# A change to a kernel

A Trainium2 kernel in raw Bass. Each change is traced through the code before it is run; then its result is given, and at the end why.

## The inputs

From the reference program:

~~~python
D_MODEL = 1024
BATCH = 1
SEQ = 256
DEPTH = 2
D_MIX = D_MODEL
CONV_CH = D_MIX // 2
SGU_CH = D_MIX - CONV_CH
CONV_GROUPS = 8
SGU_HEADS = 4
SGU_HEAD_DIM = SGU_CH // SGU_HEADS
CONV_WIDTH = 31
CHUNK = 128
D_IN = 2 * CONV_CH + 2 * SGU_CH
D_FF = 2816
N_EXPERTS = 8
TOP_K = 2
N_DENSE = (DEPTH + 1) // 2
N_MOE = DEPTH // 2
EPS = 1e-6
DEPTH_2 = 1
N_META = 16
BLOCK = 128
PAD = BLOCK - N_META
HEAD_DIM = 64
SB_HEADS = 8
SB_WIDTH = SB_HEADS * HEAD_DIM
SWA_Q_HEADS = 16
SWA_KV_HEADS = 2
SWA_GROUP = SWA_Q_HEADS // SWA_KV_HEADS
SWA_WIDTH = SWA_Q_HEADS * HEAD_DIM
SWA_KV_WIDTH = SWA_KV_HEADS * HEAD_DIM
WINDOW = 128
ROPE_THETA = 10000.0
RMS_EPS = 1e-6
SPLITS = (SB_WIDTH, SB_WIDTH, SB_WIDTH, SWA_WIDTH, SWA_KV_WIDTH, SWA_KV_WIDTH, SB_WIDTH, SWA_WIDTH, D_MODEL, D_MODEL)
IN_COLS = sum(SPLITS)
_drawn_inputs = setup_inputs
def setup_inputs(seed=0):
    out = dict(first_inputs(seed))
    for name, value in second_inputs(seed + 1).items():
        if name != "x":
            out[name + "_2"] = value
    return out
def setup_inputs(seed=0):
    import zlib
    import numpy as np
    out = dict(_drawn_inputs(seed))
    spreads = {}
    factors = {'conv_nb': 3.478,
     'sgu_nb': 3.863,
     'norm_gain_2': 7.977,
     'attn_sinks_2': 8.0,
     'final_norm_gain_2': 2.707}
    for name, (base, spread) in spreads.items():
        noise = np.random.default_rng([zlib.crc32(name.encode()), seed]).standard_normal(out[name].shape)
        drawn = base * np.exp(spread * noise) if base else spread * noise
        out[name] = __import__('jax').numpy.asarray(drawn.astype(out[name].dtype))
    for name, factor in factors.items():
        out[name] = (out[name] * factor).astype(out[name].dtype)
    return out
~~~

## The kernel

This version passes the check below. Parts that the changes do not touch are left out, as marked.

~~~python
import numpy as np
import concourse.bass as bass
from concourse import mybir
F32 = mybir.dt.float32
F32R = mybir.dt.float32r
BF16 = mybir.dt.bfloat16
I32 = mybir.dt.int32
ALU = mybir.AluOpType
ACT = mybir.ActivationFunctionType
AX = mybir.AxisListType
P = 128
T = 256
NB = T // P
D = 1024
KT = D // P
# ... lines 16 to 22 left out
NE = 8
EPS = 1e-6
# ... lines 25 to 30 stand in the diff
GW = 704
TW = 352
LAYER_CHUNKS = MIX_CHUNKS + FFN_CHUNKS
MOE0 = LAYER_CHUNKS + MIX_CHUNKS
SLOTB = 2560
BCH_IN, BCH_SB, BCH_SW, BCH_OUT = 20, 2, 4, 4
Q2W = 320
META = 16
HD = 64
SBH, SWH, KVH = 8, 16, 2
SBW = SBH * HD
SWW = SWH * HD
KVW = KVH * HD
O_SBQ, O_SBK, O_SBV, O_SWQ = 0, 512, 1024, 1536
O_SWK, O_SWV, O_SBZ, O_SWZ = 2560, 2688, 2816, 3328
O_GSB, O_GSW = 4352, 5376
IN2 = 6400
QKV = O_SBZ
def constants():
# ... lines 50 to 63 left out
    before = (i[:, None] < i[None, :]).astype(float)
# ... lines 65 to 67 left out
    upto = -(i[:, None] >= i[None, :]).astype(float)
# ... lines 69 to 71 left out
    meta = np.full((P, P), NEG)
# ... lines 73 to 85 left out
def model_program(nc, a, out):
# ... lines 87 to 90 left out
    def place(name, shape, dt, cursor=None):
        cur = at if cursor is None else cursor
        t = nc.alloc_sbuf_tensor_at(name, list(shape), dt, offset=cur[0])
        cur[0] += nbytes(shape, dt)
        return t
    ring_at = at[0]
    raw = place("raw", [P, RAWS, SLOT], F32)
    high = place("high", [P, SPLITS, SLOT], F32R)
# ... lines 99 to 105 stand in the diff
    x = place("x", [P, NB, D], F32)
    xT_hi = place("xT_hi", [P, KT, T], F32R)
    xT_lo = place("xT_lo", [P, KT, T], F32R)
    gain = place("gain", [P, D], F32)
# ... lines 110 to 120 left out
    R0 = at[0]
    assert R0 + 56320 <= nc.sbuf_usable_end, (R0, nc.sbuf_usable_end)
    xn = nc.alloc_sbuf_tensor_at("xn", [P, NB, D], F32, offset=R0)
    cur = [R0 + 8192]
# ... lines 125 to 150 left out
    cur = [R0]
# ... lines 152 to 155 left out
    cur = [R0]
# ... lines 157 to 166 left out
    cur = [nc.sbuf_usable_end // 32 * 32 - 2112]
    croute = place("croute", [P, 2 * P + NE * NE + NE], F32, cur)
    before, ones = croute[:, 0:P], croute[:, P:2 * P]
# ... lines 170 to 175 left out
    cur = [R0 + 22528]
# ... lines 177 to 188 left out
    which = place("which", [P, 3, NE], F32, cur)
    planf = place("planf", [P, 4], F32, cur)
    dots = place("dots", [P, 3, 5, NE], F32, cur)
    assert cur[0] <= R0 + 22528 + 11264, cur
    meta_kv = place("meta_kv", [P, 1280], F32, spare)
# ... lines 194 to 204 stand in the diff
    sbkTm = place("sbkTm", [P, SBH // 2, 2, META], F32, cur)
    swkk = place("swkk", [P, NB, 2 * KVW], F32, cur)
    swkT = place("swkT", [P, KVH, T], F32, cur)
    swkTm = place("swkTm", [P, KVH, META], F32, cur)
# ... lines 209 to 217 left out
    work = cur[0]
    rtmp = place("rtmp", [P, (SWH + KVH) * HD], F32, [work])
    cur = [work]
    sb_a = place("sb_a", [P, 2, 3 * P], F32, cur)
    sb_m_ = place("sb_m", [P, 2, 3 * P], F32, cur)
# ... lines 223 to 227 left out
    sb_am = place("sb_am", [META, 2 * T], F32, left)
    sb_mm = place("sb_mm", [META, 2 * T], F32, left)
    sb_wm = place("sb_wm", [META, 2 * T], F32, left)
    assert left[0] <= ring_end, (left, ring_end)
    pt = place("pt", [P, 2, 4 * P], F32, [spare[0]])
    xm = place("xm", [META, D], F32, [R0 + 22528])
# ... lines 234 to 240 stand in the diff
    merged = qkv[:, :, O_SBK:O_SBK + D]
    ps = nc.alloc_psum_tensor("ps", [P, 8, 512], F32)
    TP = (4, 5)
    DOWN = (6, 7, 0, 1)
    def f(t):
        return t.bitcast(F32)
    def sem(name):
# ... lines 248 to 254 stand in the diff
    region_free = sem("region_free")
    small_landed, gain_b_landed = sem("small_landed"), sem("gain_b_landed")
# ... lines 257 to 323 left out
    def slot_view(ring, s, rows, width, kt=None):
        return ring[:, s, 0:rows * width].rearrange("p (t n) -> p t n", t=rows)
    def load(sp, c, src):
        if c >= RAWS:
            sp.wait_ge(lo_made, c - RAWS + 1)
        rows, width = src.shape[1], src.shape[2]
        sp.dma_start(slot_view(raw, c % RAWS, rows, width), src).then_inc(w_landed[c % RAWS], 16)
    def load_item(sp, i, j, src):
        sp.wait_ge(lo_made, chunk(i, j - RAWS + 1))
        rows, width = src.shape[1], src.shape[2]
        sp.dma_start(slot_view(raw, j % RAWS, rows, width), src).then_inc(w_landed[j % RAWS], 16)
    def make_high(act, c):
        act.wait_ge(w_landed[c % RAWS], 16 * (c // RAWS + 1))
        if c >= SPLITS:
            act.wait_ge(w_used, c - SPLITS + 1)
        n = words(c)
        nc.scalar.activation(high[:, c % SPLITS, 0:n], raw[:, c % RAWS, 0:n], ACT.Copy).then_inc(hi_made, 1)
    def make_high_item(act, i, j):
        act.wait_ge(w_landed[j % RAWS], 16 * (MOE0 // RAWS + j // RAWS + 1) + i * (16 * FFN_CHUNKS // RAWS))
        act.wait_ge(w_used, chunk(i, j - SPLITS + 1))
        n = words(chunk(0, j))
        nc.scalar.activation(high[:, j % SPLITS, 0:n], raw[:, j % RAWS, 0:n], ACT.Copy).then_inc(hi_made, 1)
# ... lines 346 to 356 left out
        for _ in range(count):
            nc.tensor.transpose(ps[:, bank, 0:P], ident, ident)
    def three(out, xh, xl, wh, wl, first, last):
        nc.tensor.matmul(out, xh, wh, start=first, stop=False)
        nc.tensor.matmul(out, xh, wl, start=False, stop=False)
        return nc.tensor.matmul(out, xl, wh, start=False, stop=last)
    def row_product(hT, lT, tiles, s, acc_of, blocks, first, last, rings=None, done=None):
        hr, lr = rings or (high, low)
        wh, wl = (slot_view(r, s, len(tiles), D) for r in (hr, lr))
# ... lines 366 to 382 left out
    BATCHES = ((0, 4), (4, 8), (8, 11), (11, 15), (15, 19), (19, 22))
# ... lines 384 to 389 left out
        return next(n for n, (lo, hi) in enumerate(BATCHES) if lo <= tile < hi)
    NORMS = 7
    xm_landed, meta_sum, meta_std, meta_made = sem("xm_landed"), sem("meta_sum"), sem("meta_std"), sem("meta_made")
    mt_zero, mt_filled, mt_hi_made, mt_lo_made = sem("mt_zero"), sem("mt_filled"), sem("mt_hi_made"), sem("mt_lo_made")
    masks_made = sem("masks_made")
    bz_read, meta_read = sem("bz_read"), sem("meta_read")
    rope_made, qk_filled, qk_made = sem("rope_made"), sem("qk_filled"), sem("qk_made")
    sbz_filled, sb_log_made, sb_m_made, sbs_filled, sb_w_made, sbo_filled, sbo_made = (
        sem("sbz_filled"), sem("sb_log_made"), sem("sb_m_made"), sem("sbs_filled"), sem("sb_w_made"),
        sem("sbo_filled"), sem("sbo_made"))
    sc_filled, max_made, prob_made, sink_made, den_made = (
# ... lines 401 to 407 stand in the diff
    ANG = 2 * P + P + 4 * P
    def angle(n, which):
        return csec[:, ANG + 2 * HD * n + HD * which:ANG + 2 * HD * n + HD * which + HD]
    def words_b(c):
        return KT * Q2W if c < BCH_IN else 2 * D
# ... lines 413 to 425 stand in the diff
        return 2 + 2 * b + half
    def second_loads(sp, n_items):
        sp.wait_ge(w_used, chunk(n_items, 0) - 4)
        sp.dma_start(xm[:, :], a["meta_tokens_2"]).then_inc(xm_landed, 16)
# ... lines 430 to 437 stand in the diff
                n = c - BCH_IN
# ... lines 439 to 445 stand in the diff
        sp.wait_ge(out_written, 32)
    def second_small_loads(pool):
# ... lines 448 to 450 left out
        pool.memset(sbkTm[:, :, :, :], 0.0).then_inc(mt_zero, 1)
# ... lines 452 to 457 left out
    def second_scalar(act, n_items, prepare, norm_std, xt_high):
        steps = [0]
        def step(ins):
            steps[0] += 1
            ins.then_inc(act_steps, 1)
            act.wait_ge(act_steps, steps[0])
        made = [0]
# ... lines 465 to 475 stand in the diff
        norm_std(4, 0)
        norm_std(4, 1)
        act.wait_ge(xm_landed, 16)
        nc.scalar.activation(xm_junk[:, :], xm[:, :], ACT.Square, accum_out=meta_s[:, 0:1]).then_inc(meta_sum, 1)
        act.wait_ge(meta_sum, 1)
        nc.scalar.activation(meta_s[:, 1:2], meta_s[:, 0:1], ACT.Sqrt, bias=eps[0:META, 0:1], scale=1.0 / D).then_inc(meta_std, 1)
# ... lines 482 to 487 left out
        nc.scalar.activation(mT_hi[:, :, 0:META], ps[:, 2, 0:KT * META].rearrange("p (t n) -> p t n", t=KT),
                             ACT.Copy).then_inc(mt_hi_made, 1)
        xt_high(4, 0)
        xt_high(4, 1)
        for q in range(9):
            high_upto(q + 2)
            act.wait_ge(bw_used, q + 1)
            w = min(Q2W, QKV - q * Q2W)
# ... lines 496 to 504 stand in the diff
            pair = bank.rearrange("p (t n) -> p t n", t=2)
            if n < 2:
                nc.scalar.activation(sbqT[:, 2 * n:2 * n + 2, :], pair, ACT.Copy, scale=HD ** -0.5).then_inc(qk_made, 1)
            elif n < 4:
                nc.scalar.activation(sbkT[:, 2 * n - 4:2 * n - 2, :], pair, ACT.Copy).then_inc(qk_made, 1)
            elif n == 4:
# ... lines 511 to 513 left out
                nc.scalar.activation(swkTm[:, :, :], bank[:, 4 * META:6 * META].rearrange("p (t n) -> p t n", t=2),
                                     ACT.Copy).then_inc(qk_made, 1)
            elif n == 5:
                nc.scalar.activation(swkT[:, :, :], pair, ACT.Copy).then_inc(qk_made, 1)
# ... lines 518 to 545 stand in the diff
            if w:
                act.wait_ge(pt_filled, 4 * w)
            for n in range(8):
                ins = nc.scalar.activation(prob[:, n, :], ps[:, sw_place(n)[0], sw_place(n)[1]:sw_place(n)[1] + T], ACT.Exp,
                                           bias=nmax[:, n:n + 1], accum_out=den[:, n:n + 1])
                ins.then_inc(prob_made, 1)
# ... lines 552 to 582 stand in the diff
                                         ACT.Copy).then_inc(ot_hi, 1)
        xt_high(5, 0)
        xt_high(5, 1)
        high_upto(23)
# ... lines 587 to 595 left out
    def second_vector(dve, n_items, step, norm_sum, norm_apply, xt_low):
        made = [0]
        def low_upto(c):
            while made[0] <= min(c, 29):
# ... lines 600 to 606 stand in the diff
        norm_sum(4)
        norm_apply(4, x, 0)
# ... lines 609 to 612 left out
        nc.vector.scalar_tensor_tensor(xm[:, :], xm[:, :], meta_s[:, 2:3], gain_b[0:META, :], ALU.mult, ALU.mult).then_inc(meta_made, 1)
# ... lines 614 to 619 left out
        nc.vector.tensor_tensor(mT_lo[:, :, 0:META], ps[:, 2, 0:KT * META].rearrange("p (t n) -> p t n", t=KT),
                                f(mT_hi[:, :, 0:META]), ALU.subtract).then_inc(mt_lo_made, 1)
        xt_low(4, 0)
        xt_low(4, 1)
        for q in range(9):
            low_upto(q + 2)
            if q in META_TILES:
                lo, hi, to = META_TILES[q]
# ... lines 628 to 634 stand in the diff
            s = src.rearrange("p (h d) -> p h d", h=heads)
            tmp = rtmp[0:rows, 0:heads * HD].rearrange("p (h d) -> p h d", h=heads)
# ... lines 637 to 643 left out
        step(nc.vector.tensor_copy(swkm[:, :].rearrange("p (g u d) -> p g u d", g=KVH, u=2),
                                   meta_kv[0:META, 1024:1152].rearrange("p (g o d) -> p g o d", g=KVH, o=1)
                                   .to_broadcast([META, KVH, 2, HD])))
        for b in range(NB):
            rotate(P, qkv[:, b, O_SWQ:O_SWV], SWH + KVH, b)
# ... lines 649 to 667 stand in the diff
            step(nc.vector.tensor_reduce(mx[:, :].rearrange("p (q r) -> p r q", r=2),
                                         ps[:, 0:4, :].rearrange("p (r a) (u n) -> p r (a u) n", r=2, u=2), AX.X, ALU.max))
            step(nc.vector.tensor_tensor(mx[:, :], mx[:, :], sinks[:, 8 * g:8 * g + 8], ALU.max))
            if w:
                dve.wait_ge(den_made, w)
            nc.vector.tensor_scalar(nmax[:, :], mx[:, :], -1.0, None, ALU.mult).then_inc(max_made, 1)
# ... lines 674 to 677 left out
            for fl in (1, 3):
                k = 4 * w + fl
                dve.wait_ge(pt_filled, k + 1)
                if k >= 2:
                    dve.wait_ge(pv_done, k - 1)
# ... lines 683 to 710 stand in the diff
                                            f(sbT_hi[:, 2 * m:2 * m + 2, :]), ALU.subtract).then_inc(ot_lo, 1)
        xt_low(5, 0)
        xt_low(5, 1)
        low_upto(23)
        for b in range(NB):
# ... lines 716 to 729 stand in the diff
        xt_low(6, 0)
        xt_low(6, 1)
        low_upto(29)
        def add_last(b):
            for half_ in range(2):
                part = x[:, b, half_ * 512:half_ * 512 + 512]
                if b == 0:
                    dve.wait_ge(acc_ready, 4)
                else:
                    dve.wait_ge(bw_used, BCH_IN + BCH_SB + BCH_SW + BCH_OUT)
                nc.vector.tensor_tensor(part, part, ps[:, DOWN[2 * b + half_], :], ALU.add).then_inc(x2_made, 1)
        add_last(0)
        norm_apply(6, xn, 0)
        add_last(1)
# ... lines 744 to 750 stand in the diff
        for k in range(KT):
            mm = nc.tensor.transpose(ps[:, 2, k * META:k * META + META], xm[:, k * P:k * P + P], ident[0:META, 0:META])
        mm.then_inc(mt_filled, 1)
        keep_warm(3, 16)
        norm_transposes(5, 4, 0)
# ... lines 756 to 789 stand in the diff
            if n >= 2:
                pe.wait_ge(qk_made, n - 1)
            bank = TP[n % 2]
# ... lines 793 to 798 left out
            else:
                for t in range(2):
                    for b in range(NB):
                        if n < 4:
                            first = (O_SBQ if n < 2 else O_SBK) + (2 * (n % 2) + t) * P
                            src = qkv[:, b, first:first + P]
                        elif n == 5:
                            src = swkk[:, b, t * P:t * P + P]
                        else:
                            first = O_SWQ + (2 * (n - 6) + t) * P
                            src = qkv[:, b, first:first + P]
                        mm = nc.tensor.transpose(ps[:, bank, (2 * t + b) * P:(2 * t + b + 1) * P], src, ident)
            mm.then_inc(qk_filled, 1)
        pe.wait_ge(qk_made, 10)
# ... lines 813 to 841 stand in the diff
            pe.wait_ge(sb_w_made, 2 * p + 2)
            for r in range(2):
                c = HD * (2 * p + r)
                v0, v1 = (qkv[:, b, O_SBV + c:O_SBV + c + HD] for b in range(NB))
                vm = meta_kv[0:META, 512 + c:512 + c + HD]
                o0, o1 = (ps[:, 6 + b, c:c + HD] for b in range(NB))
                nc.tensor.matmul(o0, sb_w[:, r, 0:P], v0, start=True, stop=False)
                nc.tensor.matmul(o0, sb_wm[:, r * T:r * T + P], vm, start=False, stop=True)
                nc.tensor.matmul(o1, sb_w[:, r, P:T], v0, start=True, stop=False)
                nc.tensor.matmul(o1, sb_w[:, r, T:3 * P], v1, start=False, stop=False)
# ... lines 852 to 863 stand in the diff
                pe.wait_ge(prob_made, 8 * w)
            else:
                pe.wait_ge(sb_w_made, 8)
            for n in range(8):
                bank, c = sw_place(n)
# ... lines 869 to 879 left out
        def pt_fill(w, fl):
# ... lines 881 to 885 left out
            pe.wait_ge(prob_made, 8 * w + 2 * fl + 2)
# ... lines 887 to 891 left out
        def sw_output(w, fl):
            b, g = w // 2, w % 2
# ... lines 894 to 907 stand in the diff
                else:
                    nc.tensor.matmul(o, pt[:, k % 2, 2 * n * P:2 * n * P + P], qkv[:, 0, vc:vc + HD], start=True, stop=False)
# ... lines 910 to 936 stand in the diff
        def branch(c, tiles, hT, lT, acc, first, last):
            pe.wait_ge(blo_made, c + 1)
            out_last = c == BCH_IN + BCH_SB + BCH_SW + BCH_OUT - 1
            mm = row_product(hT, lT, tiles, c % SPLITS, acc, NB, first, last, (highb, lowb), acc_ready if out_last else None)
# ... lines 941 to 948 stand in the diff
            branch(BCH_IN + BCH_SB + n, (2 * n, 2 * n + 1), xT_hi, xT_lo, merge_bank, n == 0, n == BCH_SW - 1)
        pe.wait_ge(merged_made, 8)
        big_transposes(lambda b, k: merged[:, b, k * P:k * P + P])
# ... lines 952 to 974 left out
    with nc.Block() as block:
        @block.sync
        def _(sp):
            for b in range(NB):
                sp.dma_start(x[:, b, :], a["x"][0, b * P:b * P + P, :]).then_inc(x_landed[b], 16)
            sp.dma_start(gain[:, :], a["norm_mix"][0:1, :].to_broadcast([P, D])).then_inc(gain_landed[0], 16)
            sp.dma_start(small[:, :], a["c_small"]).then_inc(small_landed, 16)
# ... lines 982 to 996 left out
            sp.wait_ge(routed, 1)
# ... lines 998 to 1005 left out
        def _(pool):
            def load_gain(n, src):
                pool.wait_ge(xn_made, 2 * n)
                pool.dma_start(gain[:, :], src.to_broadcast([P, D])).then_inc(gain_landed[1], 16)
# ... lines 1010 to 1019 left out
            def diagonals(l):
                pool.wait_ge(prep_made, 2 * l + 2)
                for k in range(TAPS):
# ... lines 1023 to 1025 left out
                    ins = pool.tensor_scalar(diag[:, k, :], ident, w, None, ALU.mult)
                ins.then_inc(diag_made, 1)
            def sgu_gain(l):
                for b in range(NB):
                    pool.wait_ge(vnorm_made, NB * SH * l + SH * (b + 1))
                    pool.tensor_tensor(v[:, b, :], v[:, b, :], sgu_g[:, :], ALU.mult).then_inc(vg_made, 1)
                    pool.wait_ge(vg_made, NB * l + b + 1)
                    pool.tensor_tensor(v[:, b, :], v[:, b, :], sgu_o[:, :], ALU.add).then_inc(vn_made, 1)
# ... lines 1034 to 1052 left out
        def _(act):
            made = [0]
            tables = [0]
            def high_upto(c):
                while made[0] <= c:
                    make_high(act, made[0])
                    made[0] += 1
# ... lines 1060 to 1077 left out
            def mixer(l):
# ... lines 1079 to 1096 left out
                for n in range(NB * SH):
                    act.wait_ge(vnorm_ready, l + 1)
                    b, hh = n // SH, n % SH
                    part = v[:, b, hh * P:hh * P + P]
# ... lines 1101 to 1122 left out
                for m in range(2):
                    act.wait_ge(yn_made, 2 * l + m + 1)
                    for t in (2 * m, 2 * m + 1):
                        ins = nc.scalar.activation(sq[:, t, :], yT[:, t, :], ACT.Silu, scale=cols[:, 8 + t:9 + t],
# ... lines 1127 to 1178 left out
            def item(i, mh, finish):
# ... lines 1180 to 1186 left out
                for j in range(3, FFN_CHUNKS + 2):
# ... lines 1188 to 1198 left out
                    if c in AFTER_T:
                        n = AFTER_T[c]
                        lo, hi = BATCHES[n]
# ... lines 1202 to 1228 left out
        def _(dve):
            made = [0]
            steps = [0]
            def low_upto(c):
                while made[0] <= c:
                    make_low(dve, made[0])
                    made[0] += 1
            def step(ins):
                steps[0] += 1
                ins.then_inc(dve_steps, 1)
                dve.wait_ge(dve_steps, steps[0])
# ... lines 1240 to 1258 left out
            def add_output(n, b):
                for half in range(2):
                    part = x[:, b, half * 512:half * 512 + 512]
# ... lines 1262 to 1276 left out
            def mixer(l):
# ... lines 1278 to 1294 left out
                def conv(first_tap, last_tap):
                    for k in range(first_tap, last_tap):
                        for n, t in enumerate(DVE_TILES, base + len(DVE_TILES) * k):
                            w = cols[:, 16 + TAPS * t + k:17 + TAPS * t + k]
                            src = cT[:, t, k:k + T]
                            if k == 0:
                                dve.wait_ge(ct_made, 2 * l + t // 2 + 1)
                                ins = nc.vector.tensor_scalar(yT[:, t, :], src, w, cols[:, 4 + t:5 + t], ALU.mult, ALU.add)
                            else:
                                dve.wait_ge(conv_step, n - len(DVE_TILES) + 1)
                                ins = nc.vector.scalar_tensor_tensor(yT[:, t, :], src, w, yT[:, t, :], ALU.mult, ALU.add)
# ... lines 1306 to 1324 left out
                for b in range(NB):
                    dve.wait_ge(sp_filled, 2 * l + b + 1)
                    dve.wait_ge(u_made, 2 * l + b + 1)
                    for hh in range(SH):
                        part = u[:, b, hh * P:hh * P + P]
# ... lines 1330 to 1784 left out
~~~

## The check

Each version is built for the chip and then run in the instruction-level simulator with its race detector on. The run must end, and the outputs must be finite and agree with the reference within bounds. A version can fail by a data race, a semaphore race, a deadlock, NaN or inf, wrong values, a read of memory that it has not written, or a refusal by the build. The simulator fills memory that was never written with NaN and refuses most reads of bytes that still belong to an earlier tile. The race detector takes semaphore waits and drains, with what follows from them, as order. Queue order serves between TensorE's matmuls and transposes, except in the row-tile case below; on another engine it does not order a compute instruction's write after an earlier compute instruction's read, whatever the distance. It also counts as data races, when nothing orders them, two engines on one PSUM bank and 32-partition quadrant, reads included; two matmuls from different row tiles of one tiling mode into one bank and quadrant; and two Pool instructions in which different Q7 cores both read or both write the same 16 partitions, the cores being counted from each operand's start partition. A wait on an engine's compute instruction covers its earlier compute instructions. Most reads of SBUF or PSUM bytes last written under another tensor's name are refused, padding included.

## Change 1, to the kernel above

~~~diff
--- before.py
+++ after.py
@@ -25,6 +25,7 @@
 ITEMS = NE + (2 * T) // (P + 1)
 NEG = -1e30
 RAWS, SPLITS = 4, 3
+RAWSB = 3
 SLOT = 3072
 MIX_CHUNKS = 12
 FFN_CHUNKS = 24
@@ -99,7 +100,7 @@
     low = place("low", [P, SPLITS, SLOT], F32R)
     ring_end = at[0]
     curb = [ring_at]
-    rawb = place("rawb", [P, RAWS, SLOTB], F32, curb)
+    rawb = place("rawb", [P, RAWSB, SLOTB], F32, curb)
     highb = place("highb", [P, SPLITS, SLOTB], F32R, curb)
     lowb = place("lowb", [P, SPLITS, SLOTB], F32R, curb)
     spare = curb
@@ -194,11 +195,12 @@
     mT_hi = place("mT_hi", [P, KT, P], F32R, spare)
     mT_lo = place("mT_lo", [P, KT, P], F32R, spare)
     swqT_at = [spare[0] - 8192]
+    z_sw = place("z_sw", [P, NB, SWW], F32, spare)
     assert spare[0] <= ring_end, (spare, ring_end)
     swqT = place("swqT", [P, SWH // 2, T], F32, swqT_at)
     cur = [R0]
     qkv = place("qkv", [P, NB, QKV], F32, cur)
-    sbz = place("sbz", [P, NB, Q2W], F32, cur)
+    z_sb = place("z_sb", [P, NB, SBW], F32, cur)
     gates_at = cur[0]
     sbqT = place("sbqT", [P, SBH // 2, T], F32, cur)
     sbkT = place("sbkT", [P, SBH // 2, T], F32, cur)
@@ -234,7 +236,7 @@
     gain_b = place("gain_b", [P, D], F32, [R0 + 22528 + 4096])
     xm_junk = place("xm_junk", [META, D], F32, [R0 + 33792])
     cur = [gates_at]
-    gsig = place("gsig", [P, NB, 2 * D], F32, cur)
+    gsig = place("gsig", [P, 2, NB, D], F32, cur)
     sbT_hi = place("sbT_hi", [P, SBW // P, T], F32R, cur)
     sbT_lo = place("sbT_lo", [P, SBW // P, T], F32R, cur)
     assert cur[0] <= nc.sbuf_usable_end
@@ -248,7 +250,7 @@
         return nc.alloc_semaphore(name)
     w_landed = [sem(f"w_landed{s}") for s in range(RAWS)]
     hi_made, lo_made, w_used = sem("hi_made"), sem("lo_made"), sem("w_used")
-    wb_landed = [sem(f"wb_landed{s}") for s in range(RAWS)]
+    wb_landed = [sem(f"wb_landed{s}") for s in range(RAWSB)]
     bhi_made, blo_made, bw_used = sem("bhi_made"), sem("blo_made"), sem("bw_used")
     x_landed = [sem(f"x_landed{b}") for b in range(NB)]
     gain_landed = [sem("gain0_landed"), sem("gain_landed")]
@@ -401,7 +403,7 @@
         sem("sc_filled"), sem("max_made"), sem("prob_made"), sem("sink_made"), sem("den_made"))
     pt_filled, pt_act, pt_dve, pv_done, swo_made = (
         sem("pt_filled"), sem("pt_act"), sem("pt_dve"), sem("pv_done"), sem("swo_made"))
-    zs_made, zmul_made, gs_made = sem("zs_made"), sem("zmul_made"), sem("gs_made")
+    block_ready, swz_made = sem("block_ready"), sem("swz_made")
     ot_filled, ot_hi, ot_lo = sem("ot_filled"), sem("ot_hi"), sem("ot_lo")
     merged_made, x2_made, out_written = sem("merged_made"), sem("x2_made"), sem("out_written")
     upto, minus_ones = csec[:, 0:P], csec[:, P:2 * P]
@@ -413,13 +415,18 @@
     META_TILES = {1: (192, 320, 0), 2: (0, 320, 128), 3: (0, 320, 448), 4: (0, 256, 768), 8: (0, 256, 1024)}
     META_ORDER = sorted(META_TILES)
     SBO, SWO = O_SBQ, O_SWQ
-    def gates_of(q):
+    def gate_pieces(q):
         out = []
-        for kind, start, width, to in (("z", O_SBZ, SBW, SBO), ("z", O_SWZ, SWW, SWO), ("g", O_GSB, 2 * D, 0)):
+        for func, start, width, target in ((ACT.Silu, O_SBZ, SBW, lambda b: z_sb[:, b, :]), (ACT.Silu, O_SWZ, SWW, lambda b: z_sw[:, b, :]),
+                                           (ACT.Sigmoid, O_GSB, D, lambda b: gsig[:, 0, b, :]),
+                                           (ACT.Sigmoid, O_GSB + D, D, lambda b: gsig[:, 1, b, :])):
             lo, hi = max(start, q * Q2W), min(start + width, (q + 1) * Q2W)
             if lo < hi:
-                out.append((kind, lo - q * Q2W, hi - q * Q2W, to + lo - start))
+                out.append((func, lo - q * Q2W, hi - q * Q2W, [target(b)[:, lo - start:hi - start] for b in range(NB)]))
         return out
+    SW_FIRST = 13
+    SB_BANKS = (2, 2, 0, 2)
+    SB_META = (4, 4, 5, 4)
     def sw_place(n):
         return 2 * (n % 2) + n // 4, (n // 2 % 2) * T
     def merge_bank(b, half):
@@ -430,8 +437,8 @@
         sp.dma_start(gain_b[:, :], a["norm_gain_2"][0:1, :].to_broadcast([P, D])).then_inc(gain_b_landed, 16)
         sp.wait_ge(lo_made, chunk(n_items, 0))
         for c in range(BCH_IN + BCH_SB + BCH_SW + BCH_OUT):
-            if c >= RAWS:
-                sp.wait_ge(blo_made, c - RAWS + 1)
+            if c >= RAWSB:
+                sp.wait_ge(blo_made, c - RAWSB + 1)
             if c < BCH_IN:
                 src = a["w_in_2"][0, :, c * Q2W:c * Q2W + Q2W].rearrange("(t p) n -> p t n", p=P)
             else:
@@ -439,7 +446,7 @@
                 w, n = ((a["w_branch_sb_2"], n) if n < BCH_SB else (a["w_branch_swa_2"], n - BCH_SB)
                         if n < BCH_SB + BCH_SW else (a["w_out_2"], n - BCH_SB - BCH_SW))
                 src = w[0, 2 * n * P:(2 * n + 2) * P, :].rearrange("(t p) n -> p t n", p=P)
-            sp.dma_start(slot_view(rawb, c % RAWS, src.shape[1], src.shape[2]), src).then_inc(wb_landed[c % RAWS], 16)
+            sp.dma_start(slot_view(rawb, c % RAWSB, src.shape[1], src.shape[2]), src).then_inc(wb_landed[c % RAWSB], 16)
         for b in range(NB):
             sp.wait_ge(xn_made, 2 * NORMS - 1 + b)
             sp.dma_start(out[0, b * P:b * P + P, :], xn[:, b, :]).then_inc(out_written, 16)
@@ -465,11 +472,11 @@
         def high_upto(c):
             while made[0] <= min(c, 29):
                 c1 = made[0]
-                act.wait_ge(wb_landed[c1 % RAWS], 16 * (c1 // RAWS + 1))
+                act.wait_ge(wb_landed[c1 % RAWSB], 16 * (c1 // RAWSB + 1))
                 if c1 >= SPLITS:
                     act.wait_ge(bw_used, c1 - SPLITS + 1)
                 n = words_b(c1)
-                nc.scalar.activation(highb[:, c1 % SPLITS, 0:n], rawb[:, c1 % RAWS, 0:n], ACT.Copy).then_inc(bhi_made, 1)
+                nc.scalar.activation(highb[:, c1 % SPLITS, 0:n], rawb[:, c1 % RAWSB, 0:n], ACT.Copy).then_inc(bhi_made, 1)
                 made[0] += 1
         prepare(ACT.Sqrt)
         act.wait_ge(tp_freed, fill_no(n_items, 4))
@@ -496,9 +503,19 @@
             for b in range(NB):
                 ins = nc.scalar.activation(qkv[:, b, q * Q2W:q * Q2W + w], ps[:, 2 * (q % 2) + b, 0:w], ACT.Copy)
                 if q == 8:
-                    nc.scalar.activation(sbz[:, b, 0:Q2W - w], ps[:, 2 * (q % 2) + b, w:Q2W], ACT.Silu).then_inc(zs_made, 1)
-                else:
-                    ins.then_inc(bz_read, 1)
+                    ins = nc.scalar.activation(z_sb[:, b, 0:Q2W - w], ps[:, 2 * (q % 2) + b, w:Q2W], ACT.Silu)
+                ins.then_inc(bz_read, 1)
+        def read_block(q, b, bank):
+            for func, lo, hi, targets in gate_pieces(q):
+                ins = nc.scalar.activation(targets[b], ps[:, bank, lo:hi], func)
+            ins.then_inc(bz_read, 1)
+        def read_tile(q):
+            act.wait_ge(bw_used, q + 1)
+            for b in range(NB):
+                read_block(q, b, 2 * (q % 2) + b)
+        for q in (9, 10):
+            high_upto(q + 2)
+            read_tile(q)
         for n in range(10):
             act.wait_ge(qk_filled, n + 1)
             bank = ps[:, TP[n % 2], :]
@@ -518,28 +535,38 @@
             else:
                 nc.scalar.activation(swqT[:, 2 * n - 12:2 * n - 10, :], pair, ACT.Copy, scale=HD ** -0.5).then_inc(qk_made, 1)
         def sb_log(p):
-            s = 3 * (p % 2)
+            s, meta = SB_BANKS[p], SB_META[p]
             act.wait_ge(sbz_filled, p + 1)
             if p:
                 act.wait_ge(sb_m_made, 2 * p)
             nc.scalar.activation(sb_a[:, :, :], ps[:, s:s + 2, 0:3 * P], ACT.Abs)
-            step(nc.scalar.activation(sb_am[:, :], ps[0:META, s + 2, :], ACT.Abs))
+            step(nc.scalar.activation(sb_am[:, :], ps[0:META, meta, :], ACT.Abs))
             nc.scalar.activation(sb_a[:, :, :], sb_a[:, :, :], ACT.Exp, scale=-1.0)
             step(nc.scalar.activation(sb_am[:, :], sb_am[:, :], ACT.Exp, scale=-1.0))
             nc.scalar.activation(sb_a[:, :, :], sb_a[:, :, :], ACT.Ln, bias=one[:, 0:1]).then_inc(sb_log_made, 1)
             nc.scalar.activation(sb_am[:, :], sb_am[:, :], ACT.Ln, bias=one[0:META, 0:1]).then_inc(sb_log_made, 1)
         def sb_weights(p):
-            s = 3 * (p % 2)
+            s, meta = SB_BANKS[p], SB_META[p]
             act.wait_ge(sbs_filled, p + 1)
             if p:
                 act.wait_ge(sbo_filled, p)
             nc.scalar.activation(sb_w[:, :, :], ps[:, s:s + 2, 0:3 * P], ACT.Exp).then_inc(sb_w_made, 1)
-            nc.scalar.activation(sb_wm[:, :], ps[0:META, s + 2, :], ACT.Exp).then_inc(sb_w_made, 1)
-        high_upto(11)
+            nc.scalar.activation(sb_wm[:, :], ps[0:META, meta, :], ACT.Exp).then_inc(sb_w_made, 1)
+        high_upto(13)
         sb_log(0)
-        for p in range(1, 4):
-            sb_log(p)
-            sb_weights(p - 1)
+        act.wait_ge(bw_used, 12)
+        for b in range(NB):
+            read_block(11, b, b)
+        sb_weights(0)
+        high_upto(14)
+        sb_log(1)
+        act.wait_ge(bw_used, 13)
+        for b in range(NB):
+            read_block(12, b, b)
+        sb_weights(1)
+        sb_log(2)
+        sb_log(3)
+        sb_weights(2)
         sb_weights(3)
         for w in range(4):
             act.wait_ge(max_made, 2 * w + 2)
@@ -552,31 +579,23 @@
             nc.scalar.activation(esink[:, :], esink[:, :], ACT.Exp).then_inc(sink_made, 1)
             for fl in (0, 2):
                 k = 4 * w + fl
+                if w < 3 and fl == 0:
+                    act.wait_ge(block_ready, 2 * w + 1)
+                    read_block(SW_FIRST + w, 0, 7)
                 act.wait_ge(pt_filled, k + 1)
                 if k >= 2:
                     act.wait_ge(pv_done, k - 1)
                 nc.scalar.activation(pt[:, 0, :], ps[:, TP[0], :], ACT.Copy).then_inc(pt_act, 1)
-        zs = [2]
-        gs = [0]
-        for q in range(9, BCH_IN):
+            if w < 3:
+                act.wait_ge(bw_used, SW_FIRST + w + 1)
+                read_block(SW_FIRST + w, 1, 7)
+                high_upto(SW_FIRST + w + 2)
+        for q in range(SW_FIRST + 3, BCH_IN):
             high_upto(q + 2)
-            act.wait_ge(bw_used, q + 1)
-            for kind, lo, hi, to in gates_of(q):
-                for b in range(NB):
-                    src = ps[:, 2 * (q % 2) + b, lo:hi]
-                    if kind == "z":
-                        act.wait_ge(zmul_made, zs[0] // 2)
-                        ins = nc.scalar.activation(sbz[:, b, lo:hi], src, ACT.Silu)
-                        ins.then_inc(zs_made, 1)
-                    else:
-                        if not gs[0]:
-                            act.wait_ge(swo_made, 4)
-                        ins = nc.scalar.activation(gsig[:, b, to:to + hi - lo], src, ACT.Sigmoid)
-                        ins.then_inc(gs_made, 1)
-                        gs[0] += 1
-                if kind == "z":
-                    zs[0] += 2
-            if q == 12:
+            if q == SW_FIRST + 3:
+                act.wait_ge(swo_made, 4)
+            read_tile(q)
+            if q == SW_FIRST + 3:
                 for m in range(2):
                     act.wait_ge(ot_filled, m + 1)
                     nc.scalar.activation(sbT_hi[:, 2 * m:2 * m + 2, :], ps[:, TP[m], :].rearrange("p (t n) -> p t n", t=2),
@@ -600,7 +619,7 @@
                 c1 = made[0]
                 dve.wait_ge(bhi_made, c1 + 1)
                 n = words_b(c1)
-                nc.vector.tensor_tensor(lowb[:, c1 % SPLITS, 0:n], rawb[:, c1 % RAWS, 0:n], f(highb[:, c1 % SPLITS, 0:n]),
+                nc.vector.tensor_tensor(lowb[:, c1 % SPLITS, 0:n], rawb[:, c1 % RAWSB, 0:n], f(highb[:, c1 % SPLITS, 0:n]),
                                         ALU.subtract).then_inc(blo_made, 1)
                 made[0] += 1
         dve.wait_ge(tp_freed, fill_no(n_items, 4))
@@ -628,7 +647,7 @@
                 k = META_ORDER.index(q)
                 dve.wait_ge(bw_used, q + 1)
                 nc.vector.tensor_copy(meta_kv[0:META, to:to + hi - lo], ps[0:META, 6 + k % 2, 0:hi - lo]).then_inc(meta_read, 1)
-        dve.wait_ge(zs_made, 2)
+        dve.wait_ge(bz_read, 18)
         dve.wait_ge(second_landed, 32)
         half = HD // 2
         def rotate(rows, src, heads, n):
@@ -649,19 +668,21 @@
             nc.vector.tensor_copy(swkk[:, b, :].rearrange("p (g u d) -> p g u d", g=KVH, u=2),
                                   qkv[:, b, O_SWK:O_SWV].rearrange("p (g o d) -> p g o d", g=KVH, o=1)
                                   .to_broadcast([P, KVH, 2, HD])).then_inc(rope_made, 1)
-        low_upto(11)
+        low_upto(12)
         def sb_m(p):
-            s = 3 * (p % 2)
+            s, meta = SB_BANKS[p], SB_META[p]
             if p:
                 dve.wait_ge(sbs_filled, p)
             dve.wait_ge(sb_log_made, 2 * p + 2)
             nc.vector.scalar_tensor_tensor(sb_m_[:, :, :], ps[:, s:s + 2, 0:3 * P], 0.0, sb_a[:, :, :], ALU.max, ALU.add).then_inc(sb_m_made, 1)
-            nc.vector.scalar_tensor_tensor(sb_mm[:, :], ps[0:META, s + 2, :], 0.0, sb_am[:, :], ALU.max, ALU.add).then_inc(sb_m_made, 1)
+            nc.vector.scalar_tensor_tensor(sb_mm[:, :], ps[0:META, meta, :], 0.0, sb_am[:, :], ALU.max, ALU.add).then_inc(sb_m_made, 1)
         for p in range(4):
             sb_m(p)
+            if p < 2:
+                low_upto(13 + p)
         for b in range(NB):
             dve.wait_ge(sbo_filled, 4)
-            nc.vector.tensor_copy(qkv[:, b, SBO:SBO + SBW], ps[:, 6 + b, :]).then_inc(sbo_made, 1)
+            nc.vector.tensor_tensor(qkv[:, b, SBO:SBO + SBW], ps[:, 6 + b, :], z_sb[:, b, :], ALU.mult).then_inc(sbo_made, 1)
         for w in range(4):
             b, g = w // 2, w % 2
             dve.wait_ge(sc_filled, w + 1)
@@ -683,28 +704,18 @@
                 nc.vector.tensor_copy(pt[:, 1, :], ps[:, TP[1], :]).then_inc(pt_dve, 1)
             dve.wait_ge(pv_done, 4 * w + 4)
             dve.wait_ge(den_made, w + 1)
-            nc.vector.tensor_tensor(qkv[:, b, SWO + 512 * g:SWO + 512 * g + 512].rearrange("p (h d) -> p h d", h=8),
-                                    ps[:, 6 + w % 2, :].rearrange("p (h d) -> p h d", h=8),
+            part = qkv[:, b, SWO + 512 * g:SWO + 512 * g + 512]
+            nc.vector.tensor_tensor(part.rearrange("p (h d) -> p h d", h=8), ps[:, 6, :].rearrange("p (h d) -> p h d", h=8),
                                     rden[:, :].rearrange("p (h o) -> p h o", o=1).to_broadcast([P, 8, HD]),
                                     ALU.mult).then_inc(swo_made, 1)
-        zs = [0]
-        def gate_output(q):
-            for kind, lo, hi, to in gates_of(q):
-                if kind != "z":
-                    continue
-                zs[0] += 2
-                dve.wait_ge(zs_made, zs[0])
-                if zs[0] == 2:
-                    dve.wait_ge(sbo_made, 2)
-                    dve.wait_ge(swo_made, 4)
-                off = lo if q != 8 else 0
-                nc.vector.tensor_tensor(qkv[:, :, to:to + hi - lo], qkv[:, :, to:to + hi - lo], sbz[:, :, off:off + hi - lo],
-                                        ALU.mult).then_inc(zmul_made, 1)
-        gate_output(8)
-        for q in range(9, BCH_IN):
+            dve.wait_ge(swo_made, w + 1)
+            dve.wait_ge(bz_read, 2 * (11 if w == 0 else SW_FIRST) + 2)
+            nc.vector.tensor_tensor(part, part, z_sw[:, b, 512 * g:512 * g + 512], ALU.mult).then_inc(swz_made, 1)
+            if w < 3:
+                low_upto(SW_FIRST + w + 2)
+        for q in range(SW_FIRST + 3, BCH_IN):
             low_upto(q + 2)
-            gate_output(q)
-            if q == 12:
+            if q == SW_FIRST + 3:
                 for m in range(2):
                     dve.wait_ge(ot_hi, m + 1)
                     nc.vector.tensor_tensor(sbT_lo[:, 2 * m:2 * m + 2, :], ps[:, TP[m], :].rearrange("p (t n) -> p t n", t=2),
@@ -716,14 +727,14 @@
             for half_ in range(2):
                 c = slice(half_ * 512, half_ * 512 + 512)
                 dve.wait_ge(bw_used, BCH_IN + BCH_SB)
-                dve.wait_ge(gs_made, gs_total)
-                nc.vector.tensor_tensor(merged[:, b, c], ps[:, DOWN[2 * b + half_], :], gsig[:, b, c], ALU.mult).then_inc(merged_made, 1)
+                dve.wait_ge(bz_read, 2 * BCH_IN)
+                nc.vector.tensor_tensor(merged[:, b, c], ps[:, DOWN[2 * b + half_], :], gsig[:, 0, b, c], ALU.mult).then_inc(merged_made, 1)
         low_upto(25)
         low_upto(27)
         for b in range(NB):
             for half_ in range(2):
                 c = slice(half_ * 512, half_ * 512 + 512)
-                g2 = gsig[:, b, D + half_ * 512:D + half_ * 512 + 512]
+                g2 = gsig[:, 1, b, c]
                 dve.wait_ge(bw_used, BCH_IN + BCH_SB + BCH_SW)
                 step(nc.vector.tensor_tensor(g2, ps[:, merge_bank(b, half_), :], g2, ALU.mult))
                 nc.vector.tensor_tensor(merged[:, b, c], merged[:, b, c], g2, ALU.add).then_inc(merged_made, 1)
@@ -744,7 +755,6 @@
         dve.wait_ge(x2_made, 4)
         norm_sum(6)
         norm_apply(6, xn, 1)
-    gs_total = 2 * sum(kind == "g" for q in range(9, BCH_IN) for kind, *_ in gates_of(q))
     def second_tensor(pe, n_items, norm_transposes):
         keep_warm(3, 16)
         pe.wait_ge(meta_made, 1)
@@ -756,34 +766,31 @@
         norm_transposes(5, 4, 1)
         pe.wait_ge(mt_lo_made, 1)
         pe.wait_ge(xt_lo, 20)
-        def input_tile(q):
+        def tile_block(q, b, bank, kts):
+            wh, wl = (slot_view(r, q % SPLITS, KT, Q2W) for r in (highb, lowb))
+            for k in kts:
+                mm = three(ps[:, bank, 0:Q2W], xT_hi[:, k, b * P:b * P + P], xT_lo[:, k, b * P:b * P + P],
+                           wh[:, k, :], wl[:, k, :], k == 0, k == KT - 1)
+            return mm
+        def input_tile(q, first_bank=None):
             pe.wait_ge(blo_made, q + 1)
-            if q >= 2:
-                pe.wait_ge(*read_of(q - 2))
-            wh, wl = (slot_view(r, q % SPLITS, KT, Q2W) for r in (highb, lowb))
             if q in META_TILES:
                 lo, hi, _ = META_TILES[q]
                 n = META_ORDER.index(q)
+                wh, wl = (slot_view(r, q % SPLITS, KT, Q2W) for r in (highb, lowb))
                 if n >= 2:
                     pe.wait_ge(meta_read, n - 1)
                 for k in range(KT):
                     three(ps[:, 6 + n % 2, 0:hi - lo], mT_hi[:, k, :], mT_lo[:, k, :], wh[:, k, lo:hi], wl[:, k, lo:hi],
                           k == 0, k == KT - 1)
-            for k in range(KT):
-                for b in range(NB):
-                    mm = three(ps[:, 2 * (q % 2) + b, 0:Q2W], xT_hi[:, k, b * P:b * P + P], xT_lo[:, k, b * P:b * P + P],
-                               wh[:, k, :], wl[:, k, :], k == 0, k == KT - 1)
+            for b in range(NB):
+                mm = tile_block(q, b, (2 * (q % 2) if first_bank is None else first_bank) + b, range(KT))
             mm.then_inc(bw_used, 1)
-        def read_of(q):
-            if q < 8:
-                return bz_read, 2 * q + 2
-            if q == 8:
-                return zs_made, 2
-            pieces = [(k, t) for t in range(8, q + 1) for k, *_ in gates_of(t)]
-            last = gates_of(q)[-1][0]
-            count = 2 * sum(k == last for k, _ in pieces)
-            return (zs_made, count) if last == "z" else (gs_made, count)
-        for q in range(9):
+        def wait_read(q):
+            pe.wait_ge(bz_read, 2 * q + 2)
+        for q in range(11):
+            if q >= 2:
+                wait_read(q - 2)
             input_tile(q)
         pe.wait_ge(rope_made, 2)
         for n in range(10):
@@ -813,29 +820,33 @@
         pe.wait_ge(masks_made, 3)
         mmx = dict(skip_group_check=True)
         def sb_scores(p):
-            s = 3 * (p % 2)
-            if p >= 2:
-                pe.wait_ge(sb_w_made, 2 * p - 2)
+            s, meta = SB_BANKS[p], SB_META[p]
+            if p == 0:
+                wait_read(9)
+            elif p == 2:
+                wait_read(12)
+            else:
+                pe.wait_ge(sb_w_made, 2 if p == 1 else 4)
             for r in range(2):
                 rows = slice(64 * r, 64 * r + 64)
                 nc.tensor.matmul(ps[:, s + r, 0:T], sbkT[rows, p, 0:P], sbqT[rows, p, :], start=True, stop=False, **mmx)
                 nc.tensor.matmul(ps[:, s + r, T:3 * P], sbkT[rows, p, P:T], sbqT[rows, p, P:T], start=False, stop=False, **mmx)
                 nc.tensor.matmul(ps[:, s + r, 0:P], identb[:, :], sbm[:, :], start=False, stop=False, **mmx)
                 nc.tensor.matmul(ps[:, s + r, T:3 * P], identb[:, :], sbm[:, :], start=False, stop=False, **mmx)
-                mm = nc.tensor.matmul(ps[0:META, s + 2, r * T:r * T + T], sbkTm[:, p, r, :], sbqT[:, p, :],
+                mm = nc.tensor.matmul(ps[0:META, meta, r * T:r * T + T], sbkTm[:, p, r, :], sbqT[:, p, :],
                                       start=(r == 0), stop=False, **mmx)
             mm.then_inc(sbz_filled, 1)
         def sb_suffix(p):
-            s = 3 * (p % 2)
+            s, meta = SB_BANKS[p], SB_META[p]
             pe.wait_ge(sb_m_made, 2 * p + 2)
             for r in range(2):
                 nc.tensor.matmul(ps[:, s + r, 0:T], upto, sb_m_[:, r, 0:T], start=False, stop=False, **mmx)
                 nc.tensor.matmul(ps[:, s + r, T:3 * P], upto, sb_m_[:, r, T:3 * P], start=False, stop=False, **mmx)
                 nc.tensor.matmul(ps[:, s + r, P:T], minus_ones, sb_m_[:, r, T:3 * P], start=False, stop=True, **mmx)
                 c = r * T
-                nc.tensor.matmul(ps[0:META, s + 2, c:c + T], upto[0:META, 0:META], sb_mm[:, c:c + T], start=False, stop=False, **mmx)
-                nc.tensor.matmul(ps[0:META, s + 2, c:c + T], minus_ones[:, 0:META], sb_m_[:, r, 0:T], start=False, stop=False, **mmx)
-                mm = nc.tensor.matmul(ps[0:META, s + 2, c + P:c + T], minus_ones[:, 0:META], sb_m_[:, r, T:3 * P],
+                nc.tensor.matmul(ps[0:META, meta, c:c + T], upto[0:META, 0:META], sb_mm[:, c:c + T], start=False, stop=False, **mmx)
+                nc.tensor.matmul(ps[0:META, meta, c:c + T], minus_ones[:, 0:META], sb_m_[:, r, 0:T], start=False, stop=False, **mmx)
+                mm = nc.tensor.matmul(ps[0:META, meta, c + P:c + T], minus_ones[:, 0:META], sb_m_[:, r, T:3 * P],
                                       start=False, stop=True, **mmx)
             mm.then_inc(sbs_filled, 1)
         def sb_output(p):
@@ -852,12 +863,23 @@
                 mm = nc.tensor.matmul(o1, sb_wm[:, r * T + P:r * T + T], vm, start=False, stop=True)
             mm.then_inc(sbo_filled, 1)
         sb_scores(0)
+        wait_read(10)
+        input_tile(11, 0)
+        sb_suffix(0)
+        pe.wait_ge(blo_made, 13)
+        wait_read(11)
+        tile_block(12, 0, 0, range(KT))
+        sb_output(0)
         sb_scores(1)
-        for p in range(4):
-            sb_suffix(p)
-            sb_output(p)
-            if p + 2 < 4:
-                sb_scores(p + 2)
+        tile_block(12, 1, 1, range(KT)).then_inc(bw_used, 1)
+        sb_suffix(1)
+        sb_scores(2)
+        sb_output(1)
+        sb_scores(3)
+        sb_suffix(2)
+        sb_output(2)
+        sb_suffix(3)
+        sb_output(3)
         def sw_scores(w):
             b, g = w // 2, w % 2
             if w:
@@ -894,14 +916,14 @@
             k = 4 * w + fl
             pe.wait_ge(pt_act if k % 2 == 0 else pt_dve, k // 2 + 1)
             if fl == 0:
-                if w >= 2:
-                    pe.wait_ge(swo_made, w - 1)
+                if w:
+                    pe.wait_ge(swo_made, w)
                 else:
-                    pe.wait_ge(sbo_made, w + 1)
+                    pe.wait_ge(sbo_made, 1)
             vc = O_SWV + HD * g
             for n in range(2):
                 c = HD * (2 * fl + n)
-                o = ps[:, 6 + w % 2, c:c + HD]
+                o = ps[:, 6, c:c + HD]
                 if b == 0:
                     nc.tensor.matmul(o, pt[0:META, k % 2, 2 * n * P:2 * n * P + P], meta_kv[0:META, 1152 + HD * g:1152 + HD * g + HD],
                                      start=True, stop=False)
@@ -910,27 +932,41 @@
                 mm = nc.tensor.matmul(o, pt[:, k % 2, (2 * n + 1) * P:(2 * n + 2) * P], qkv[:, b, vc:vc + HD],
                                       start=False, stop=True)
             mm.then_inc(pv_done, 1)
+        def gate_block(w, b):
+            if w < 3:
+                q = SW_FIRST + w
+                pe.wait_ge(blo_made, q + 1)
+                if w == 0 and b == 0:
+                    pe.wait_ge(sbo_made, 2)
+                else:
+                    pe.wait_ge(bz_read, 2 * q + b)
+                tile_block(q, b, 7, range(KT)).then_inc(bw_used if b else block_ready, 1)
         for w in range(4):
             sw_scores(w)
+            gate_block(w, 0)
             pt_fill(w, 0)
             pt_fill(w, 1)
             sw_output(w, 0)
+            gate_block(w, 1)
             pt_fill(w, 2)
             sw_output(w, 1)
             pt_fill(w, 3)
             sw_output(w, 2)
             sw_output(w, 3)
-        for q in range(9, BCH_IN):
+        pe.wait_ge(prob_made, 32)
+        for q in range(SW_FIRST + 3, BCH_IN):
+            if q >= SW_FIRST + 5:
+                wait_read(q - 2)
             input_tile(q)
-            if q == 12:
-                pe.wait_ge(zmul_made, 1 + sum(k == "z" for t in range(9, 11) for k, *_ in gates_of(t)))
+            if q == SW_FIRST + 3:
+                pe.wait_ge(sbo_made, 2)
                 for m in range(2):
                     for t in range(2):
                         for b in range(NB):
                             first = SBO + (2 * m + t) * P
                             mm = nc.tensor.transpose(ps[:, TP[m], (2 * t + b) * P:(2 * t + b + 1) * P], qkv[:, b, first:first + P], ident)
                     mm.then_inc(ot_filled, 1)
-        pe.wait_ge(zmul_made, sum(k == "z" for t in range(8, BCH_IN) for k, *_ in gates_of(t)))
+        pe.wait_ge(swz_made, 4)
         pe.wait_ge(ot_lo, 2)
         big_transposes(lambda b, k: qkv[:, b, SWO + k * P:SWO + k * P + P])
         pe.wait_ge(xt_lo, 24)
@@ -941,8 +977,7 @@
             mm.then_inc(bw_used, 1)
         def down_bank(b, half):
             return DOWN[2 * b + half]
-        pe.wait_ge(*read_of(19))
-        pe.wait_ge(*read_of(18))
+        wait_read(BCH_IN - 1)
         for n in range(BCH_SB):
             branch(BCH_IN + n, (2 * n, 2 * n + 1), sbT_hi, sbT_lo, down_bank, n == 0, n == BCH_SB - 1)
         for n in range(BCH_SW):
~~~

### Trace

1. The diff, in order.
- `RAWSB = 3`; `rawb`, `wb_landed`, its loads, the `high_upto` reads and the `low_upto` reads go from 4 slots to 3.
- `z_sw` [P,2,1024] is added in the ring's spare space. `sbz` (2560 bytes) becomes `z_sb` (4096 bytes), and `gates_at` moves with it.
- `gsig` becomes [P,2,NB,D].
- `zs_made, zmul_made, gs_made` go; `block_ready, swz_made` come. `bz_read` now counts every block.
- `gates_of` becomes `gate_pieces`, with `SW_FIRST`, `SB_BANKS` and `SB_META` added.
- ScalarE: `read_block` and `read_tile`; tiles 9 and 10 move before the transposes, 11 and 12 into the sb phase, 13 to 15 into the sw loop.
- VectorE: `z_sb` is multiplied during evacuation; `z_sw` is multiplied per w; merging uses the new `gsig` layout.
- TensorE: `tile_block`, `gate_block`, new banks for tiles 11 and 13 to 15, and sw output in bank 6 only.

2. Ring space in bytes. The ring is 12288 × (4+3+3) = 122880. The second layer uses 10240 × 9 = 92160, then `meta_kv` 5120, `mT_hi` and `mT_lo` 8192, and `z_sw` 8192, giving 113664. That leaves 9216 for the three 2048-byte `sb_*m` tensors, which need 6144 if `left` starts at `spare`; that line is left out. `swqT_at` is taken before `z_sw`, so `swqT` covers only the `mT` pair. Those are last read at tile 8, and the `swqT` copies follow `qk_filled`. Closed as far as the lines show.

3. `gate_pieces` by tile. Tile 8 gives `z_sb` 0:64. Tile 9 gives 64:384. Tile 10 gives `z_sb` 384:512 and `z_sw` 0:192. Tile 11 gives `z_sw` 192:512, tile 12 gives 512:832, and tile 13 gives 832:1024 plus `gsig[:,0,b,0:128]`. Tiles 14 and 15 reach `gsig` column 768 of half 0. Tile 16 is the first to touch half 1.

4. Does the early `gsig` write hit live data? `gates_at` is R0+22528+4096 = R0+26624. `gsig[:,0]` covers R0+26624 to 34816, which is exactly `sbqT` and `sbkT`. Their last readers are the `sb_scores` matmuls, ahead of `gate_block(0,0)` on TensorE, and ScalarE waits on that block. Half 1 starts at `sbkTm`, and tile 16 is read after `act.wait_ge(swo_made, 4)`. Closed.

5. The shift also moves `sbkTm`: R0+26624+8192 = R0+34816, up to 35328. `xm_junk` is fixed at R0+33792 to 37888 on partitions 0 to 15. Before the change `sbkTm` ended at R0+33792 exactly. Now `pool.memset(sbkTm[:, :, :, :], 0.0)` and the ScalarE Square into `xm_junk` name the same bytes. Square's visible wait is `xm_landed`; the Pool waits before the memset (lines 448 to 450) and other norm waits are left out. This is a possible race, or, if the memset comes first, a later read of bytes written under `xm_junk`. The printed lines do not settle it.

6. Weights through 3 raw slots. Chunk 13's load waits for `blo_made` 11, reached by VectorE's `low_upto(10)` before the rotations. `high_upto(13)` needs `bw_used` 11, reached by tile 10. Chunk 14 needs `blo_made` 12 and `bw_used` 12: `low_upto(12)` precedes `sb_m(0)`, and tile 11 is issued before `sb_suffix(0)`. `low_upto(13)` and `low_upto(14)` follow `sb_m(0)` and `sb_m(1)`. ScalarE makes high 13 before `sb_log(0)` and high 14 before `sb_log(1)`. No cycle here.

7. The sb banks. p=0 and p=1 use 2, 3 and 4; p=2 uses 0, 1 and 5; p=3 uses 2, 3 and 4. `sb_scores(0)` waits `wait_read(9)` = `bz_read` 20, covering banks 2 and 3. Tile 11 goes to banks 0 and 1 after `bz_read` 22. Tile 12 follows `bz_read` 24, b=0 in bank 0 and b=1 in bank 1. `sb_scores(2)` waits for 26, both blocks of tile 12 read. `sb_scores(1)` waits `sb_w_made` 2, and `sb_scores(3)` waits 4. Each bank's reader has a wait ahead of its next writer.

8. The sw loop, w=0. `gate_block(0,0)` waits `blo_made` 14 and `sbo_made` 2, fills bank 7 and increments `block_ready` to 1. ScalarE at fl=0 waits `block_ready` 1, reads, and `bz_read` goes from 26 to 27. `gate_block(0,1)` waits `2 * q + b` = 27 and increments `bw_used` to 14. ScalarE waits for 14 after fl=2, reads, and `bz_read` is 28. That trip runs.

9. w=1. Before it, ScalarE made high 15 (`bw_used` 13, already reached) and VectorE ends trip 0 with low 15. `gate_block(1,0)` waits `blo_made` 15 and `bz_read` 28, both reached. Its increment is `.then_inc(bw_used if b else block_ready, 1)`. With b=0 this takes `block_ready` from 1 to 2.

10. ScalarE in the same trip executes `act.wait_ge(block_ready, 2 * w + 1)`, that is 3. Could the b=1 block supply the third increment? With b=1 the expression selects `bw_used`. `block_ready` is new in this diff, and that `then_inc` is its only increment, so it takes the values 1, 2 and 3 over the whole loop. The value 3 comes only from `gate_block(2,0)`.

11. Can TensorE reach `gate_block(2,0)`? After `gate_block(1,0)` it issues `pt_fill(1,0)`, `pt_fill(1,1)` and `sw_output(1,0)`. The last has k = 4 and waits `pt_act` at `k // 2 + 1` = 3. ScalarE gave `pt_act` 1 and 2 in trip 0 (k = 0 and 2). The third increment is the copy for k = 4, which stands after the blocked `block_ready` wait in ScalarE's stream. Were that wait passed, `gate_block(1,1)` would still want `bz_read` 29, from the same blocked `read_block(14, 0, 7)`. TensorE waits for ScalarE, and ScalarE waits for a block two stages further on TensorE. The cycle holds on every schedule.

12. Remaining places. The single output bank 6 is guarded by `pe.wait_ge(swo_made, w)`. Before the first `z_sw` multiply, `bz_read` 24 covers tile 11 for columns 0:512. For later w, `bz_read` 28 covers tile 13's last 192 columns, but w=1 needs only b=0 columns 512:1024, which are written by then. `merged` waits `bz_read` 40, equal to 2 × 20 blocks. Tiles 16 and 17 follow `prob_made` 32, which frees banks 0 to 3.

13. Ranking. The deadlock of steps 9 to 11 is certain: `block_ready` stops at 2 while ScalarE needs 3. The overlap of step 5 comes earlier in the program, but whether it is unordered depends on lines left out. The forecast is a hang in the second trip of the sw loop, with a data race on `sbkTm` and `xm_junk` as the alternative.

Verdict before the run: it deadlocks (chance of passing: 2 in 100).

### Result

The version failed with a data race.

~~~text
RaceCondition: Single-core race (core 0)
WRITE(xm_junk_159) without proper synchronization with prior op WRITE(sbkTm_130) which is Pool instruction #102, but this WRITE is only synchronized with Pool instructions through #97.
Prior Instruction I-864 :  PL Memset out=[dt.float32@sbkTm_130_set:[[128, 128], [1, 128]]] mode=Const constant=0  update:S[mt_zero]++1
Current Instruction I-1814 : ACT Activation wait:S[xm_landed]>=16 out=[dt.float32@xm_junk_159_set:[[1024, 16], [1, 1024]], dt.float32@meta_s_141_set:[[4, 16], [1, 1]]] in=[dt.float32@xm_157_set:[[1024, 16], [1, 1024]], 0, 1, 0] func=ActivationFunctionType.Square  update:S[meta_sum]++1
~~~

## Trying a fix

Step 5 found it: Pool #102 (I-864) clears `sbkTm_130`, while Square I-1814 is synchronized only through Pool #97. Moving `xm_junk` to R0+35328 restores its span over exactly `swkk` and `swkT`. Steps 9 to 11 found the next fault: `block_ready` must be awaited at `w + 1`.

~~~diff
--- before.py
+++ after.py
@@ -235,5 +235,5 @@
     xm = place("xm", [META, D], F32, [R0 + 22528])
     gain_b = place("gain_b", [P, D], F32, [R0 + 22528 + 4096])
-    xm_junk = place("xm_junk", [META, D], F32, [R0 + 33792])
+    xm_junk = place("xm_junk", [META, D], F32, [R0 + 35328])
     cur = [gates_at]
     gsig = place("gsig", [P, 2, NB, D], F32, cur)
@@ -581,5 +581,5 @@
                 k = 4 * w + fl
                 if w < 3 and fl == 0:
-                    act.wait_ge(block_ready, 2 * w + 1)
+                    act.wait_ge(block_ready, w + 1)
                     read_block(SW_FIRST + w, 0, 7)
                 act.wait_ge(pt_filled, k + 1)
~~~

`xm_junk` now begins at the end of `sbkTm` and ends at R0+39424, where `swkTm` begins, so the memset and Square share no bytes. The waits for 1, 2 and 3 match the three `gate_block(w, 0)` increments and remove the cycle. The main risks are an earlier tensor in the newly covered 1536 bytes and a fault past the old hang, such as the left-out placement of `left`. The printed counts otherwise close, so a pass is likely. Chance of passing: 77 in 100.

The patched version passed the check.

The run confirms both changed lines together; neither was tested alone, and the patched version was not run on a chip. The patch cures the fault: `xm_junk` and `sbkTm` no longer share bytes, and the awaited counts 1, 2 and 3 match the increments. It adds no wait and gives up no part of the change. That the newly covered 1536 bytes were safe rested partly on left-out lines.

## Why change 1 failed

The deciding rule is the checker's: two engines that write the same bytes need an order from semaphore waits or drains, whatever the values. Before the change no order was needed. `sbz` took 2 × 320 × 4 = 2560 bytes, so `sbkTm` ended at R0+33792, exactly where the fixed `xm_junk` began. `z_sb` takes 2 × 512 × 4 = 4096 bytes and moves everything placed behind it up by 1536.

The second rule is that a wait for at least a count needs that many increments that do not themselves depend on the waiter having passed that wait. Trip w has had only w + 1 increments of `block_ready`.

A chip would likely be harmed by the overlap (not run). If the memset lands first, Square leaves squares where zeros belong. `sb_scores` multiplies all partitions of `sbkTm[:, p, r, :]`, which suggests that the other head's rows must be zero; the lines that fill it are not printed. The Trainium skill's "Trainium Architecture — The Big Picture" calls unsynchronised access to the same memory a real hazard.

The trace in hindsight. Step 13 went wrong. Step 5 had the right buffers and the right bytes, but called the overlap unsettled, and step 13 ranked it below the deadlock.

Step 5 already saw that memset first is a fault, since a later read of `sbkTm` would then meet bytes written under `xm_junk`. That left only Square first as harmless, and Pool would have to wait for it; step 13 did not weigh how unlikely that wait was. The old layout made the two tensors merely touch, so the kernel had needed no such wait, and the diff adds none. Square also stands far ahead of the sw loop in `second_scalar`, so this fault is met first.

The deadlock of steps 9 to 11 holds by the code, but the first run stopped before it, so it was never seen. The patched version does not have it, because `act.wait_ge(block_ready, w + 1)` asks for 2 at w=1.

To carry over. When a change enlarges a tensor in a packed region, compare the new ranges of all the tensors behind it with those placed at fixed offsets. Where a new overlap appears, ask which order of the two accesses would be correct, and whether anything is likely to enforce that order, before ranking it below a later fault.
